# A change to a kernel

A Trainium2 kernel in raw Bass. Each change is traced through the code before it is run; then its result is given, and at the end why.

## The inputs

From the reference program:

~~~python
D_MODEL = 1024
BATCH = 1
SEQ = 1024
DEPTH = 1
RWKV_HEADS = 8
RWKV_HEAD_DIM = 64
RWKV_DIM = RWKV_HEADS * RWKV_HEAD_DIM
DECAY_LORA = 64
ICLR_LORA = 64
GATE_LORA = 128
RWKV_GN_EPS = 64e-5
FOX_HEADS = 8
FOX_HEAD_DIM = 64
FOX_DIM = FOX_HEADS * FOX_HEAD_DIM
Q_BLOCK = 128
SSM_HEADS = 16
SSM_HEAD_DIM = 64
SSM_DIM = SSM_HEADS * SSM_HEAD_DIM
SSM_GROUPS = 2
SSM_STATE = 128
CONV_WIDTH = 4
SSD_CHUNK = 128
SSM_CONV_DIM = SSM_DIM + 2 * SSM_GROUPS * SSM_STATE
NORM_EPS = 1e-5
N_BRANCHES = 3
RWKV_COLS = 3 * RWKV_DIM + DECAY_LORA + ICLR_LORA + GATE_LORA
FOX_COLS = 3 * FOX_DIM + FOX_HEADS
SSM_COLS = SSM_DIM + SSM_CONV_DIM + SSM_HEADS
GATE_COLS = N_BRANCHES * D_MODEL
OFF_FOX = RWKV_COLS
OFF_SSM = OFF_FOX + FOX_COLS
OFF_GATE = OFF_SSM + SSM_COLS
IN_COLS = OFF_GATE + GATE_COLS
N_EXPERTS = 32
N_EXPERT_GROUPS = 4
EXPERTS_PER_GROUP = N_EXPERTS // N_EXPERT_GROUPS
TOP_K = 2
D_EXPERT = 512
DISPATCH_BLOCK = 128
DEEPNORM_ALPHA = (2 * DEPTH) ** 0.25
~~~

The reference program's inputs, by name, type and shape:

~~~text
x: float32 [1, 1024, 1024]
w_in: float32 [1, 1024, 8984]
rwkv_mu: float32 [1, 1792]
rwkv_w0: float32 [1, 512]
rwkv_w_up: float32 [1, 64, 512]
rwkv_a0: float32 [1, 512]
rwkv_a_up: float32 [1, 64, 512]
rwkv_g_up: float32 [1, 128, 512]
rwkv_k_k: float32 [1, 512]
rwkv_k_a: float32 [1, 512]
rwkv_r_k: float32 [1, 512]
rwkv_gn_g: float32 [1, 512]
rwkv_gn_b: float32 [1, 512]
fox_f_bias: float32 [1, 8]
ssm_conv_w: float32 [1, 4, 1536]
ssm_conv_b: float32 [1, 1536]
ssm_dt_bias: float32 [1, 16]
ssm_a_log: float32 [1, 16]
ssm_d: float32 [1, 16]
ssm_norm_g: float32 [1, 1024]
gate_bias: float32 [1, 3, 1024]
w_br_rwkv: float32 [1, 512, 1024]
w_br_fox: float32 [1, 512, 1024]
w_br_ssm: float32 [1, 1024, 1024]
w_out: float32 [1, 1024, 1024]
ln1_g: float32 [1, 1024]
ln1_b: float32 [1, 1024]
router_w: float32 [1024, 32]
router_bias: float32 [32]
exp_w_gate: float32 [1, 32, 1024, 512]
exp_w_up: float32 [1, 32, 1024, 512]
exp_w_down: float32 [1, 32, 512, 1024]
ln2_g: float32 [1, 1024]
ln2_b: float32 [1, 1024]
~~~

## The kernel

This version passes the check below. Parts that the changes do not touch are left out, as marked.

~~~python
from contextlib import ExitStack
import numpy as np
import concourse.bass as bass
from concourse import mybir
F32 = mybir.dt.float32
F32R = mybir.dt.float32r
BF16 = mybir.dt.bfloat16
I32 = mybir.dt.int32
U32 = mybir.dt.uint32
ALU = mybir.AluOpType
ACT = mybir.ActivationFunctionType
AX = mybir.AxisListType
P = 128
D = 1024
T = 1024
KD = D // P
NT = T // P
HALF = 512
RH, HD = 8, 64
# ... lines 20 to 40 left out
GATES_IN_SI = [3 * KD - 2, 3 * KD - 1]
GATES_IN_RI, GATES_IN_RC, GATE_IN_FA, GATE_IN_RO = [KD + 5, KD + 6], [KD + 7], KD + 4, KD + 3
# ... lines 43 to 78 left out
    def __init__(self, eng, sem, per_round=0):
        self.eng, self.sem, self.n, self.base, self.per_round = eng, sem, 0, 0, per_round
    def round(self, i):
        assert self.n in (0, self.per_round) or self.base is None, (self.n, self.per_round)
        self.base, self.n = i * self.per_round, 0
# ... lines 84 to 89 left out
class Space:
# ... lines 91 to 99 left out
    def sb(self, name, shape, dt=F32):
        return self.ctx.enter_context(self.nc.sbuf_tensor(f"{self.stage}_sb_{name}", shape, dt))
    def ps(self, name, shape, dt=F32):
        return self.ctx.enter_context(self.nc.psum_tensor(f"{self.stage}_ps_{name}", shape, dt))
    def sem(self, name):
        self.sems.append(self.nc.alloc_semaphore(f"{self.stage}_{name}"))
        return self.sems[-1]
# ... lines 107 to 219 left out
            def _(sp):
                sp.dma_start(k.mats[:, 0:P], k.mats_d[:, 0:P]).then_inc(ident_in, 16)
                for t in range(NT):
                    sp.dma_start(xs[t], x_rows[t]).then_inc(x_in[t], 16)
                    if t == NT // 2:
                        sp.dma_start(w[:, :, :], k.w_tiles[T_WA]).then_inc(w_in, 16)
                sp.dma_start(k.cols[:, :], k.cols_d).then_inc(consts_in, 16)
                sp.dma_start(k.mats[:, P:], k.mats_d[:, P:RWKV_MATS]).then_inc(consts_in, 16)
                sp.dma_start(k.rwkv_mats[:, :], k.mats_d[:, RWKV_MATS:]).then_inc(consts_in, 16)
                sp.wait_ge(consts_in, 48)
            @block.gpsimd
            def _(pool):
                pool.wait_ge(w_in, 16)
                split(pool, k.next_high[:, :, :], k.next_low[:, :, :], w[:, :, :], w_rounded, 1, w_ready, w_stood)
                pool.wait_ge(w_ready, 1)
            @block.tensor
            def _(pe):
                pe.wait_ge(ident_in, 16)
                for t in range(NT):
                    pe.wait_ge(x_in[t], 16)
                    if t >= N_PS:
                        pe.wait_ge(parted, t - N_PS + 1)
                    for c in range(KD):
                        last = nc.tensor.transpose(ps[t % N_PS][:, c, :], xs[t][:, c * P:(c + 1) * P], mat(k, "ident"))
                    last.then_inc(turned, 1)
            @block.scalar
            def _(act):
                act.wait_ge(ident_in, 16)
                nc.scalar.copy(warm[:, :], k.mats[:, 0:1]).then_inc(warmed, 1)
                for t in range(NT):
                    act.wait_ge(turned, t + 1)
                    nc.scalar.copy(k.x_high[:, :, t * P:(t + 1) * P], ps[t % N_PS][:, :, :]).then_inc(rounded, 1)
                act.wait_ge(warmed, 1)
            @block.vector
            def _(dve):
                for t in range(NT):
                    at = slice(t * P, (t + 1) * P)
                    dve.wait_ge(rounded, t + 1)
                    nc.vector.tensor_tensor(k.x_low[:, :, at], ps[t % N_PS][:, :, :], k.x_high[:, :, at], ALU.subtract
                                            ).then_inc(parted, 1)
BLK = 32
PER_HEAD = P // BLK
def rwkv_inputs(nc, k):
    with Space(nc, "ri") as s:
        kx, rx, vx = (s.sb(n, [P, T]) for n in ("kx", "rx", "vx"))
        kk, sq = s.sb("kk", [P, T]), s.sb("sq", [P, T])
# ... lines 266 to 297 left out
        ahead_full = [t.rearrange("p (a c) -> p a c", a=KD) for t in (kk[:, :], sq[:, :], wa)]
# ... lines 299 to 306 left out
        with s.block() as block:
# ... lines 308 to 386 left out
            def _(pool):
                for t in range(1, len(tiles)):
                    for j in range(2):
                        w.cut(pool, t, j)
                def cut_ahead(n):
                    b = (GATE_AT + n) % 2
                    pool.wait_ge(projected, GATE_AT + n - 1)
                    pool.wait_ge(ahead_in[n], 16)
                    split(pool, w.high[b][:, :, :], w.low[b][:, :, :], ahead_full[n], ahead_rounded, n + 1, ahead_ready, w.stood)
                cut_ahead(0)
                cut_ahead(1)
                pool.wait_ge(solved, 1)
                nc.gpsimd.tensor_copy(inv_t[:, 1].rearrange("p i j -> p j i"), inv[:, 1]).then_inc(inv_turned, 1)
                cut_ahead(2)
            @block.tensor
            def _(pe):
# ... lines 403 to 441 left out
                for i in range(RT):
# ... lines 443 to 473 left out
                    both(ps_x, mat(k, "head_ones"), sq).then_inc(norm_sum, 1)
# ... lines 475 to 524 left out
            def _(act):
                def move(out, ps, t, sem):
                    nc.scalar.activation(out[:, :], flat(ps), ACT.Copy, scale=keep[:, t:t + 1]).then_inc(sem, 1)
# ... lines 528 to 544 left out
                def sigmoids(i):
# ... lines 546 to 548 left out
                    nc.scalar.activation(sg, flat(ps_x), ACT.Sigmoid, bias=col(k, "w0", i)).then_inc(sg_ready, 1)
# ... lines 550 to 552 left out
                    nc.scalar.activation(rate, flat(ps_t), ACT.Sigmoid, bias=col(k, "a0", i)).then_inc(rate_ready, 1)
# ... lines 554 to 564 left out
                for i in range(RT):
# ... lines 566 to 576 left out
                    nc.scalar.activation(sq[:, :], kk[:, :], ACT.Square).then_inc(sq_ready, 1)
                    act.wait_ge(cc_ready, i + 1)
                    nc.scalar.activation(e_pos, cc, ACT.Exp, scale=-KAPPA).then_inc(exps_ready, 1)
                    act.wait_ge(exps_ready, 4 * i + 1)
                    nc.scalar.activation(e_neg, cc, ACT.Exp, scale=KAPPA).then_inc(exps_ready, 1)
                    nc.scalar.activation(e_ex, cx, ACT.Exp, scale=-KAPPA).then_inc(exps_ready, 1)
                    nc.scalar.activation(k.decays[:, i, :], span[:, :], ACT.Exp, scale=-KAPPA).then_inc(exps_ready, 1)
# ... lines 584 to 586 left out
                    nc.scalar.activation(sq[:, :], sq[:, :], ACT.Ln).then_inc(log_ready, 1)
                    act.wait_ge(log_ready, i + 1)
                    nc.scalar.activation(sq[:, :], sq[:, :], ACT.Exp, scale=-0.5).then_inc(norm_ready, 1)
# ... lines 590 to 623 left out
                def keep_ahead(n, ps, to):
                    act.wait_ge(projected, GATE_AT + n + 1)
                    nc.scalar.activation(to, flat(ps), ACT.Sigmoid, bias=col(k, "gate_bias", ahead[n])).then_inc(ahead_kept, 1)
# ... lines 627 to 632 left out
            def _(dve):
# ... lines 634 to 645 left out
                for i in range(RT):
# ... lines 647 to 660 left out
                    ts(sq[:, :], flat(ps_x), 1e-24, None, ALU.max).then_inc(norm_floored, 1)
# ... lines 662 to 668 left out
                    then(tt(kk[:, :], kk[:, :], sq[:, :], ALU.mult))
# ... lines 670 to 710 left out
def rwkv_chunks(nc, k):
    with Space(nc, "rc") as s:
# ... lines 713 to 756 left out
        with s.block() as block:
# ... lines 758 to 937 left out
            def _(pool):
                for b in range(2):
                    for t in (x, xt):
                        nc.gpsimd.memset(t[b][:, :, :], 0.0).then_inc(zeroed[b], 1)
                with pool.Fori(1, KD + 1) as i:
                    for b in range(2):
                        w.cut(pool, 2 * i + b, b)
            @block.scalar
            def _(act):
# ... lines 947 to 977 left out
                def keep_gate(c):
# ... lines 979 to 982 left out
                    nc.scalar.activation(gate, ps_g[:, :, :].rearrange("p a b -> p (a b)"), ACT.Sigmoid,
                                         bias=col(k, "gate_bias", g)).then_inc(gate_kept, 1)
# ... lines 985 to 1002 left out
def rwkv_merge(nc, k):
    with Space(nc, "ro") as s:
        g_up = [s.sb(f"g_up{b}", [P, P]) for b in range(2)]
        yc, sq, sd = ([s.sb(f"{n}{b}", [P, T]) for b in range(2)] for n in ("yc", "sq", "sd"))
# ... lines 1007 to 1019 left out
        (bonus_loaded, summed, centered, sq_ready, squares_summed, gate_done, eps_set, log_ready, sd_ready, gated, last, o_rounded,
         o_ready, b_in, b_rounded, b_ready, b_stood, b_done, merged, stored) = (s.sem(n) for n in (
             "bonus_loaded", "summed", "centered", "sq_ready", "squares_summed", "gate_done", "eps_set", "log_ready", "sd_ready",
             "gated", "last", "o_rounded", "o_ready", "b_in", "b_rounded", "b_ready", "b_stood", "b_done", "merged", "stored"))
# ... lines 1024 to 1029 left out
        with s.block() as block:
            @block.sync
            def _(sp):
# ... lines 1033 to 1056 left out
                for i in range(KD):
# ... lines 1058 to 1060 left out
                    sp.dma_start(k.merged_d[i], k.merged[:, i, :]).then_inc(stored, 16)
                    if i + 2 < KD:
                        gates(i + 2)
                sp.wait_ge(stored, 16 * KD)
            @block.gpsimd
            def _(pool):
                pool.wait_ge(ahead_in, 16)
                split(pool, k.next_high[:, :, :], k.next_low[:, :, :], w[:, :, :], w_rounded, 1, w_ready, w_stood)
                for i in range(KD):
                    if i >= 2:
                        pool.wait_ge(b_done, i - 1)
                    pool.wait_ge(b_in, 16 * i + 16)
                    split(pool, high_b[i % 2][:, :, :], low_b[i % 2][:, :, :], w_b[:, :, :], b_rounded, i + 1, b_ready, b_stood)
                    if i == 2:
                        pool.wait_ge(w_in, 16)
                        pool.wait_ge(ahead_done, 1)
                        split(pool, k.next_high[:, :, :], k.next_low[:, :, :], w[:, :, :], w_rounded, 2, w_ready, w_stood)
                pool.wait_ge(w_ready, 2)
            @block.tensor
            def _(pe):
# ... lines 1081 to 1093 left out
                for i in range(RT):
# ... lines 1095 to 1099 left out
                    both(ps_v, mat(k, "head_ones"), sq[i % 2]).then_inc(squares_summed, 1)
# ... lines 1101 to 1123 left out
            def _(act):
# ... lines 1125 to 1128 left out
                for i in range(RT):
# ... lines 1130 to 1132 left out
                    nc.scalar.activation(sq[i % 2][:, :], yc[i % 2][:, :], ACT.Square).then_inc(sq_ready, 1)
# ... lines 1134 to 1138 left out
                    nc.scalar.activation(sd[i % 2][:, :], flat(ps_v), ACT.Ln, bias=eps[:, :], scale=1.0 / HD
                                         ).then_inc(log_ready, 1)
                    act.wait_ge(log_ready, i + 1)
                    nc.scalar.activation(sd[i % 2][:, :], sd[i % 2][:, :], ACT.Exp, scale=-0.5).then_inc(sd_ready, 1)
# ... lines 1143 to 1146 left out
                nc.scalar.activation(sq[0][:, :], flat(ps_a), ACT.Sigmoid, bias=col(k, "gate_bias", GATE_IN_RO)
                                     ).then_inc(ahead_kept, 1)
                act.wait_ge(ahead_kept, 1)
                act.dma_start(k.gates_d[GATE_IN_RO], sq[0][:, :]).then_inc(ahead_out, 16)
                act.wait_ge(ahead_out, 16)
            @block.vector
            def _(dve):
# ... lines 1154 to 1165 left out
                for i in range(RT):
# ... lines 1167 to 1170 left out
                    y, inv = yc[i % 2][:, :], sd[i % 2][:, :]
# ... lines 1172 to 1188 left out
DT_AT, SMALL = 32, 48
def fox_project(nc, k):
    with Space(nc, "fp") as s:
# ... lines 1192 to 1197 left out
        raw, ab, ln, sums = (k.room[0:SMALL, 6 + n, :] for n in range(4))
        fs, ds = slice(0, FH), slice(DT_AT, SMALL)
        carry, dt = k.room[0:SMALL, 4, :], ab[ds, :]
        bias, a_exp = s.sb("bias", [SMALL, 1]), s.sb("a_exp", [SMALL, 1])
# ... lines 1202 to 1208 left out
        stored = [s.sem(f"stored{b}") for b in range(2)]
# ... lines 1210 to 1212 left out
        (a_ready, dt_ready, cums_ready, grown, tok_done, tok_copied, row_ready, end_done, dec_arg, dec_ready) = (
            s.sem(n) for n in ("a_ready", "dt_ready", "cums_ready", "grown", "tok_done", "tok_copied", "row_ready",
# ... lines 1215 to 1222 left out
        with s.block() as block:
            @block.sync
            def _(sp):
                sp.dma_start(w_small[:, :, :], k.w_small).then_inc(small_loaded, 16)
                sp.wait_ge(cleared, 2)
                sp.dma_start(bias[fs, :], k.f_bias).then_inc(bias_in, 16)
                sp.dma_start(bias[ds, :], k.dt_bias).then_inc(bias_in, 16)
                sp.dma_start(a_exp[ds, :], k.a_log).then_inc(bias_in, 16)
                for b in range(2):
                    sp.sem_inc(stored[b], 32)
                def store(t, b):
                    sp.wait_ge(parted, t + 3)
                    for n, part in ((0, qk_high), (1, qk_low)):
                        sp.dma_start(qk_d[n, bass.ds(t, 1)].rearrange("a p s -> (a p) s"), part[b][:, :].bitcast(F32)).then_inc(stored[b], 16)
# ... lines 1237 to 1246 left out
                for b in range(2):
                    sp.wait_ge(stored[b], 32 + 32 * pairs)
                sp.wait_ge(cums_ready, 1)
                sp.dma_start(k.ssm_c[0], sums[ds, :]).then_inc(cums_stored, 16)
                sp.wait_ge(grown, 1)
                sp.dma_start(k.ssm_c[1], ln[ds, :]).then_inc(cums_stored, 16)
# ... lines 1253 to 1288 left out
            def _(act):
                def keep_high(n):
                    act.wait_ge(projected, n + 3)
                    act.wait_ge(stored[n % 2], 32 * (n // 2) + 32)
                    nc.scalar.activation(qk_high[n % 2][:, :], ps[n % 2][:, :, :].rearrange("p a b -> p (a b)"), ACT.Copy,
                                         scale=HD ** -0.5 if n < pairs else 1.0).then_inc(copied, 1)
                keep_high(0)
                act.wait_ge(raw_done, 1)
                nc.scalar.activation(ln[:, :], ab[:, :], ACT.Exp).then_inc(log_done, 1)
                act.wait_ge(log_done, 1)
                nc.scalar.activation(ln[:, :], ln[:, :], ACT.Ln, bias=1.0).then_inc(log_done, 1)
# ... lines 1300 to 1304 left out
                nc.scalar.activation(ln[ds, :], sums[ds, :], ACT.Exp).then_inc(grown, 1)
# ... lines 1306 to 1315 left out
            def _(pool):
                pool.wait_ge(small_loaded, 16)
                split(pool, high_small[:, :, :], low_small[:, :, :], w_small[:, :, :], rounded, 1, small_ready, stood)
                w.cut(pool, 1, 1)
                for t in range(2, 2 * pairs):
                    w.cut(pool, t, t % 2)
                    if t in (4, 6):
                        at = slice((t - 4) // 2 * KD // 2, (t - 2) // 2 * KD // 2)
                        pool.wait_ge(v_loaded, 16)
                        split(pool, high_v[:, at, :], low_v[:, at, :], w_v[:, at, :], rounded, t // 2, v_ready, stood)
                w.cut(pool, 2 * pairs, 0)
                pool.wait_ge(w.ready, 2 * pairs + 2)
            @block.vector
            def _(dve):
# ... lines 1330 to 1332 left out
                v.memset(bias[:, :], 0.0).then_inc(cleared, 1)
                v.memset(a_exp[:, :], 0.0).then_inc(cleared, 1)
                v.tensor_copy(last_row[:, :], mat(k, "ident")[:, P - 1:P].to_broadcast([P, P])).then_inc(row_ready, 1)
                def keep_low(n):
                    dve.wait_ge(copied, n + 1)
                    dve.wait_ge(stored[n % 2], 32 * (n // 2) + 32)
# ... lines 1339 to 1346 left out
                link(v.tensor_scalar(raw[:, :], ps_s[0:SMALL, :, :].rearrange("p a b -> p (a b)"), bias[:, :], None, ALU.add))
# ... lines 1348 to 1350 left out
                v.scalar_tensor_tensor(dt, raw[ds, :], 0.0, ln[ds, :], ALU.max, ALU.add).then_inc(dt_ready, 1)
# ... lines 1352 to 1357 left out
                link(v.tensor_tensor(raw[fs, :], raw[fs, :], ln[fs, :], ALU.subtract))
# ... lines 1359 to 1373 left out
def fox_attend(nc, k):
    with Space(nc, "fa") as s:
# ... lines 1376 to 1406 left out
        with s.block() as block:
            @block.sync
            def _(sp):
                sp.wait_ge(consts, 6)
                def load(h, b):
                    def part(n, at):
                        return k.fox_qk[n, bass.ds(at, 1)].rearrange("o d s -> (o d) s")
                    for to, src in ((q_both[b][0:HD, :], part(0, h)), (q_both[b][HD:P, :], part(1, h)),
                                    (k_high[b][0:HD, :], part(0, h + FH)), (k_high[b][HD:P, :], part(0, h + FH)),
                                    (q_high[b][0:HD, :], part(0, h)), (k_low[b][0:HD, :], part(1, h + FH)),
                                    (q_high[b][HD:HD + 2, :], k.fox_c[:, bass.ds(h, 1)].rearrange("n o s -> (n o) s")),
                                    (k_low[b][HD + 2:HD + 4, :], k.fox_c[:, bass.ds(h, 1)].rearrange("n o s -> (n o) s"))):
                        sp.dma_start(to.bitcast(F32), src).then_inc(loaded[b], 16)
                load(0, 0)
                load(1, 1)
                with sp.Fori(1, FH // 2) as r:
                    for b in range(2):
                        sp.wait_ge(scored, NT * (2 * r + b - 1))
                        load(2 * r + b, b)
# ... lines 1426 to 1492 left out
            def _(act):
# ... lines 1494 to 1496 left out
                nc.scalar.activation(gate, ps_t[:, :, :].rearrange("p c t -> p (c t)"), ACT.Sigmoid,
                                     bias=col(k, "gate_bias", GATE_IN_FA)).then_inc(gate_kept, 1)
# ... lines 1499 to 1504 left out
                def head(h, b):
                    for i in range(NT):
# ... lines 1507 to 1514 left out
                        nc.scalar.activation(p[i % 2][:, 0:n], ps_s[i % 2][:, 0:n], ACT.Exp, bias=neg_max[i % 2][:, :],
# ... lines 1516 to 1521 left out
            def _(pool):
                pool.wait_ge(loaded[1], 128)
                pool.wait_ge(gate_out, 16)
                pool.dma_start(w[:, :, :], k.w_tiles[T_GATE + KD]).then_inc(w_in, 16)
                pool.wait_ge(w_in, 16)
                split(pool, k.next_high[:, :, :], k.next_low[:, :, :], w[:, :, :], w_rounded, 1, w_ready, w_stood)
                pool.wait_ge(w_ready, 1)
# ... lines 1529 to 1534 left out
                nc.vector.tensor_scalar(far[:, :], mat(k, "before"), NEG, None, ALU.mult).then_inc(consts, 1)
# ... lines 1536 to 1578 left out
def ssm_inputs(nc, k):
    with Space(nc, "si") as s:
# ... lines 1581 to 1598 left out
        with s.block() as block:
            @block.sync
            def _(sp):
                w.start(sp)
                for t in range(1, NCONV):
                    w.load(sp, k, t, t + T_XBC)
                for n, g in enumerate(GATES_IN_SI):
                    w.load(sp, k, NCONV + n, T_GATE + g)
                w.load(sp, k, NCONV + 2, T_Z)
# ... lines 1608 to 1633 left out
            def _(act):
# ... lines 1635 to 1656 left out
                nc.scalar.activation(out[0][:, :], ps[0][:, :, :].rearrange("p a b -> p (a b)"), ACT.Sigmoid,
                                     bias=col(k, "gate_bias", GATES_IN_SI[0])).then_inc(gate_kept, 1)
# ... lines 1659 to 1681 left out
            def _(dve):
# ... lines 1683 to 1698 left out
                def scale(t):
# ... lines 1700 to 1706 left out
                scale(0)
                with dve.Fori(1, ST // 2) as i:
                    for b in range(2):
                        body(2 * i + b, b, True)
                        scale(2 * i + b - 1)
                body(ST, 0, True)
                scale(ST - 1)
                for t in range(ST + 1, NCONV):
                    body(t, t % 2, True)
def ssm_mix(nc, k):
    PAIRS, PER = SH // 2, ST // SG
    with Space(nc, "sm") as s:
        lm = [k.mixer_oT[:, b, :].rearrange("p (c t) -> p c t", t=P) for b in range(2)]
        grow = k.mixer_oT[:, 2, :]
# ... lines 1721 to 1729 left out
        (grow_in, cb_done, cb_masked, xd_ready, arg_ready, l_ready, m_ready, d_done, st_ready, carried_done,
         carried_grown, diag_done, y_taken, grow_added, z_done, silu_done, gated, squared, acc_added, summed, root_done,
         inv_done, normed, eps_set, link_s) = (s.sem(n) for n in (
             "grow_in", "cb_done", "cb_masked", "xd_ready", "arg_ready", "l_ready", "m_ready", "d_done", "st_ready",
             "carried_done", "carried_grown", "diag_done", "y_taken", "grow_added", "z_done", "silu_done", "gated", "squared",
             "acc_added", "summed", "root_done", "inv_done", "normed", "eps_set", "link_s"))
# ... lines 1736 to 1742 left out
        with s.block() as block:
            @block.sync
            def _(sp):
# ... lines 1746 to 1750 left out
                def growth(i):
                    if i >= 1:
                        sp.wait_ge(grow_added, i)
                    for n in range(2):
                        sp.dma_start(grow[n * HD:(n + 1) * HD, :], k.ssm_c[1, 2 * i + n:2 * i + n + 1, :].partition_broadcast(HD)
# ... lines 1756 to 1773 left out
            def _(pe):
# ... lines 1775 to 1820 left out
                def sums(g):
                    pe.wait_ge(acc_added, (PER - 2) * (g + 1))
                    pe.wait_ge(squared, PER * (g + 1))
# ... lines 1824 to 1843 left out
            def _(act):
# ... lines 1845 to 1848 left out
                def silu(i):
                    act.wait_ge(z_done, i + 1)
                    if i >= 1:
                        j = (i - 1) % PER
                        if j == 0:
                            act.wait_ge(squared, i)
# ... lines 1855 to 1861 left out
                def square(i):
                    act.wait_ge(gated, i + 1)
                    if i == PER:
                        act.wait_ge(normed, PER)
                    to = acc if i % PER == 0 else zs
                    nc.scalar.activation(to[:, :], y(i), ACT.Square).then_inc(squared, 1)
                def root(g):
                    act.wait_ge(summed, g + 1)
                    nc.scalar.activation(acc[:, :], flat(ps_d), ACT.Ln, bias=eps[:, :], scale=1.0 / (PER * P)
                                         ).then_inc(root_done, 1)
                    act.wait_ge(root_done, g + 1)
                    nc.scalar.activation(acc[:, :], acc[:, :], ACT.Exp, scale=-0.5).then_inc(inv_done, 1)
                nc.scalar.activation(zs[:, :], flat(ps_z), ACT.Sigmoid, bias=col(k, "gate_bias", GATES_IN_SI[1])
# ... lines 1875 to 1888 left out
            def _(pool):
# ... lines 1890 to 1894 left out
                def add(i):
                    if i % PER in (1, 2):
                        pool.wait_ge(squared, i + 1)
# ... lines 1898 to 1911 left out
            def _(dve):
# ... lines 1913 to 1946 left out
                def grown(i):
                    dve.wait_ge(carried_done, i + 1)
                    dve.wait_ge(grow_in, 32 * i + 32)
                    v.tensor_tensor(grow[:, P:T], grow[:, P:T], flat(ps_f)[:, P:T], ALU.mult).then_inc(carried_grown, 1)
                def take(i):
# ... lines 1952 to 1955 left out
                    v.tensor_tensor(y(i)[:, P:T], y(i)[:, P:T], grow[:, P:T], ALU.add).then_inc(grow_added, 1)
# ... lines 1957 to 1960 left out
                def norm(g):
                    dve.wait_ge(inv_done, g + 1)
                    dve.wait_ge(squared, PER * (g + 1))
                    for j in range(PER):
                        t = PER * g + j
                        v.scalar_tensor_tensor(y(t), y(t), col(k, "norm_g", t), acc[:, :], ALU.mult, ALU.mult).then_inc(normed, 1)
# ... lines 1967 to 1970 left out
                for i in range(PAIRS):
                    grown(i)
# ... lines 1973 to 1983 left out
                dve.wait_ge(normed, PER)
                dve.wait_ge(grow_added, PAIRS)
def merge_branch(nc, k, n, made):
    n_c, at, o = RT, n * RT, k.mixer_oT
    with Space(nc, f"mg{n}") as s:
# ... lines 1989 to 1997 left out
        g_done, b_done, g_ready, merged, termed, summing, before_in, stored = (s.sem(m) for m in (
            "g_done", "b_done", "g_ready", "merged", "termed", "summing", "before_in", "stored"))
# ... lines 2000 to 2010 left out
        with s.block() as block:
            @block.sync
            def _(sp):
# ... lines 2014 to 2024 left out
                with sp.Fori(0, KD) as i:
                    sp.wait_ge(merged, i + 3)
                    sp.dma_start(k.merged_d[bass.ds(i, 1)].rearrange("a p t -> (a p) t"), tile_of(k.merged, i)
                                 ).then_inc(stored, 16)
                sp.wait_ge(stored, 16 * KD)
            @block.gpsimd
            def _(pool):
                def cut(i, b):
                    if 1 <= i < n_own:
                        w.cut(pool, i, b)
                    pool.wait_ge(b_done, i + 1)
                    pool.wait_ge(b_in, i * 16 + 16)
                    split(pool, high_b[b][:, :, :], low_b[b][:, :, :], w_b[:, :, :], b_rounded, i + 1, b_ready, b_stood)
                tiles(pool, cut)
                pool.wait_ge(g_done, n_own + 2)
                w.cut(pool, n_own, 0)
                pool.wait_ge(w.ready, n_own + 2)
# ... lines 2042 to 2061 left out
            def _(act):
# ... lines 2063 to 2066 left out
                def sigmoid(i, b):
# ... lines 2068 to 2071 left out
                    nc.scalar.activation(gate, flat(ps_g[b]), ACT.Sigmoid, bias=col(k, "gate_bias", i + n * KD)
# ... lines 2073 to 2103 left out
def merge_ssm(nc, k):
    gates = [k.mixer_oT[:, c, :] for c in range(RT)] + [k.ssm[:, ST + c, :] for c in range(NCONV - ST)]
    with Space(nc, "mg2") as s:
# ... lines 2107 to 2110 left out
        y_gated, y_squared, squares_summed, root_done, inv_done, normed, eps_set = (s.sem(m) for m in (
            "y_gated", "y_squared", "squares_summed", "root_done", "inv_done", "normed", "eps_set"))
# ... lines 2113 to 2118 left out
        with s.block() as block:
            @block.sync
            def _(sp):
                w.start(sp)
                for i in range(1, n_own):
                    w.load(sp, k, i, T_GATE + 2 * KD + i)
                for i in range(KD):
                    if i == KD - 2:
                        sp.dma_start(k.w_out_first, k.w_out[:, 0:2, :]).then_inc(k.w_out_in, 16)
                    sp.wait_ge(w.ready, n_own + i + 1)
                    sp.dma_start(w.full[:, :, :], k.w_br[i, :, 2 * RT:2 * RT + ST, :]).then_inc(w.loaded, 16)
            @block.gpsimd
            def _(pool):
                for t in range(1, n_own + KD):
                    w.cut(pool, t, t % 2)
# ... lines 2134 to 2165 left out
            def _(act):
# ... lines 2167 to 2173 left out
                nc.scalar.activation(k.ssm_acc[:, :], flat(ps[3]), ACT.Ln, bias=eps[:, :], scale=1.0 / (PER * P)
                                     ).then_inc(root_done, 1)
                act.wait_ge(root_done, 1)
                nc.scalar.activation(k.ssm_acc[:, :], k.ssm_acc[:, :], ACT.Exp, scale=-0.5).then_inc(inv_done, 1)
                for i in range(n_own):
                    act.wait_ge(used, i + 3)
                    nc.scalar.activation(gates[i], flat(ps[i % 4]), ACT.Sigmoid, bias=col(k, "gate_bias", 2 * KD + i)
                                         ).then_inc(gate_kept, 1)
                    if i == n_own - 2:
                        act.wait_ge(used, n_own + 2)
                        act.wait_ge(normed, PER)
# ... lines 2185 to 2187 left out
            def _(dve):
# ... lines 2189 to 2192 left out
                for t in range(PER, ST):
                    nc.vector.scalar_tensor_tensor(k.ssm[:, t, :], k.ssm[:, t, :], col(k, "norm_g", t), k.ssm_acc[:, :],
                                                   ALU.mult, ALU.mult).then_inc(normed, 1)
                dve.wait_ge(normed, PER)
# ... lines 2197 to 2213 left out
def layer_norm(nc, dve, link, r, out, ln, mv, stats, sd, halves, stood, aggregated, wait_root):
    v = nc.vector
    link(v.bn_stats(stats[:, 0, :], r[:, 0:HALF]))
    v.bn_stats(stats[:, 1, :], r[:, HALF:D]).then_inc(halves, 1)
# ... lines 2218 to 2220 left out
    link(v.scalar_tensor_tensor(r[:, :], r[:, :], mv[:, 0:1], ln[:, 0, :], ALU.subtract, ALU.mult))
    wait_root()
    link(v.reciprocal(sd[:, :], sd[:, :]))
    return v.scalar_tensor_tensor(out, r[:, :], sd[:, :], ln[:, 1, :], ALU.mult, ALU.add)
def choose_experts(nc, k, link, bias, grids, rows, lo, hi):
# ... lines 2226 to 2240 left out
    link(tt(sel, k.aff[:, lo:hi, :], bias[:, :].unsqueeze(1).to_broadcast([P, n_t, E]), ALU.add))
# ... lines 2242 to 2254 left out
def out_project(nc, k):
    with Space(nc, "op") as s:
        w = s.sb("w", [P, KD - 2, D])
        w_parts = [k.w_out_first] + [w[:, 2 * n:2 * n + 2, :] for n in range(KD // 2 - 1)]
        w_high, w_low = (s.sb(n, [P, KD, D], F32R) for n in ("w_high", "w_low"))
        high, low = ([s.sb(f"{n}{b}", [P, KD, P], F32R) for b in range(2)] for n in ("high", "low"))
        r = [s.sb(f"r{b}", [P, D]) for b in range(2)]
        x1 = [s.sb(f"x1{b}", [P, D]) for b in range(2)]
        ln = s.sb("ln", [P, 2, D])
        w_r, b_r = s.sb("w_r", [P, KD, E]), s.sb("b_r", [P, E])
        xt = [s.sb(f"xt{b}", [P, KD, P]) for b in range(2)]
        stats, mv, sd, eps = s.sb("stats", [P, 2, 6]), s.sb("mv", [P, 2]), s.sb("sd", [P, 1]), s.sb("eps", [P, 1])
# ... lines 2267 to 2274 left out
        stored = [s.sem(f"stored{b}") for b in range(2)]
# ... lines 2276 to 2288 left out
        with s.block() as block:
            @block.sync
            def _(sp):
                for b in range(2):
                    sp.sem_inc(stored[b], 16)
                for n in range(1, KD // 2):
                    sp.dma_start(w_parts[n], k.w_out[:, 2 * n:2 * n + 2, :]).then_inc(w_in[n], 16)
                for n in range(2):
                    sp.dma_start(ln[:, n, :], k.ln1[n:n + 1, :].partition_broadcast(P)).then_inc(ln_in, 16)
# ... lines 2298 to 2301 left out
                def store(t, b):
                    sp.wait_ge(x1_ready, t + 3)
                    sp.dma_start(x1_rows[bass.ds(t, 1)].rearrange("a p d -> (a p) d"), x1[b][:, :]).then_inc(stored[b], 16)
# ... lines 2305 to 2312 left out
                for b in range(2):
                    sp.wait_ge(stored[b], 16 + 8 * NT)
            @block.gpsimd
            def _(pool):
                def round_off(t, b):
                    pool.wait_ge(projected, t + 1)
                    nc.gpsimd.tensor_copy(high[b][:, :, :], k.merged[:, :, bass.ts(t, P)]).then_inc(high_ready, 1)
                tiles(pool, round_off)
# ... lines 2321 to 2372 left out
            def _(act):
# ... lines 2374 to 2381 left out
                def root(t):
                    act.wait_ge(aggregated, t + 1)
                    nc.scalar.activation(sd[:, :], mv[:, 1:2], ACT.Sqrt, bias=eps[:, :]).then_inc(root_done, 1)
# ... lines 2385 to 2421 left out
            def _(dve):
# ... lines 2423 to 2439 left out
                def norm(t, b):
# ... lines 2441 to 2447 left out
                    dve.wait_ge(stored[b], (t - b) * 8 + 16)
                    dve.wait_ge(turned, t + 1)
                    layer_norm(nc, dve, link, r[b], x1[b][:, :], ln, mv, stats, sd, halves, stood, (aggregated, 1, t + 1),
# ... lines 2451 to 2473 left out
        before = s.sb("before", [P, NT + 1, E])
# ... lines 2475 to 2547 left out
            def _(pe):
                mm = nc.tensor.matmul
                pe.wait_ge(picked, 2)
                mm(ps_count[:, 0:E], mat(k, "ones"), before[:, NT, :], start=True, stop=True).then_inc(counted, 1)
                mm(ps_rank[:, :, :], mat(k, "before"), both[:, :, :], start=True, stop=False)
                mm(ps_rank[:, :, :], mat(k, "ones"), before[:, 0:NT, :], start=False, stop=True).then_inc(ranked, 1)
                for n in range(IDLE_PRODUCTS):
                    mm(ps_idle[:, :], mat(k, "ident"), k.mats[:, 0:HALF], start=True, stop=True)
                for j in range(2):
                    pe.wait_ge(listed, j + 1)
                    for n in range(NT):
                        m = mm(ps_slots[:, 0:N_LISTED], at_place[:, j, n, :], in_block[:, j, n, :], start=(n + j == 0),
                               stop=(n + j == NT))
                m.then_inc(slots_done, 1)
            @block.gpsimd
            def _(pool):
                for b in range(2):
                    nc.gpsimd.memset(k.xb[b][:, :], 0.0).then_inc(cleared, 1)
                pool.wait_ge(cleared, 2)
            @block.scalar
            def _(act):
                for part in range(3):
                    for h in range(2):
                        load_expert(act, k, 0, part, h)
                for part in range(2):
                    for h in range(2):
                        act.wait_ge(k.landing[part][h], 16)
                        nc.scalar.copy(part_half(k.high[part], h), part_half(k.landed[part], h)).then_inc(high_done, 1)
                act.wait_ge(high_done, 4)
# ... lines 2577 to 2585 left out
def experts(nc, k):
    with Space(nc, "ex") as s:
# ... lines 2588 to 2591 left out
        y = [s.sb(f"y{b}", [P, D]) for b in range(2)]
# ... lines 2593 to 2611 left out
        with s.block() as block:
            @block.sync
            def _(sp):
# ... lines 2615 to 2627 left out
                for n, to in enumerate(X1_LANDED):
# ... lines 2629 to 2631 left out
                    sp.dma_start(k.landed[to][:, :].rearrange("p (t d) -> p t d", d=D), k.x1_d[n * HALF:(n + 1) * HALF, :].rearrange(
                        "(t p) d -> p t d", p=P)).then_inc(k.x1_in[n], 16)
                sp.wait_ge(low_ready[LAST_DOWN], 2 * E + 2)
                for n, row in ((0, k.ln2[0:1, :]), (1, k.ln2[1:2, :])):
                    sp.dma_start(k.landed[LAST_DOWN][:, n * D:(n + 1) * D], row.partition_broadcast(P)).then_inc(k.x1_in[2], 16)
# ... lines 2637 to 2666 left out
            def _(pe):
# ... lines 2668 to 2694 left out
                def down(e, b):
                    pe.wait_ge(h_low_ready, e + 2)
                    pe.wait_ge(y_kept, e + 1)
                    for half in range(2):
                        for c in range(FF):
                            if half == 0 and c % (FF // 2) == 0:
                                pe.wait_ge(low_ready[2], 2 * e + 1 + c // (FF // 2))
                            m = product(e, b, 2, ps_y[:, half, :], ht, c, c * D + half * HALF, FF)
# ... lines 2703 to 2719 left out
                for half in range(2):
                    for c in range(FF):
                        m = product(E - 2, 0, 2, ps_y[:, half, :], ht, c, c * D + half * HALF, FF)
# ... lines 2723 to 2727 left out
                for half, ps in ((0, ps_g), (1, ps_u)):
                    for c in range(FF):
                        m = product(E - 1, 1, LAST_DOWN, ps[:, :], last_ht, c, c * D + half * HALF, FF)
                    m.then_inc(last_done, 1)
            @block.scalar
            def _(act):
# ... lines 2734 to 2784 left out
                nc.scalar.copy(y[1][:, HALF:D], ps_u[:, :]).then_inc(last_kept, 1)
# ... lines 2786 to 2847 left out
def overflow_experts(nc, k):
    with Space(nc, "ov") as s:
        w_g, w_u, w_d = s.sb("w_g", [P, KD, DE]), s.sb("w_u", [P, KD, DE]), s.sb("w_d", [P, FF, D])
        xb, idx, row, w_idx = k.xb[0], s.sb("idx", [P, 1], U32), s.sb("row", [P, 1], U32), s.sb("w_idx", [P, 1], U32)
        xt, gate, h, ht = s.sb("xt", [P, KD, P]), s.sb("gate", [P, DE]), s.sb("h", [P, DE]), s.sb("ht", [P, FF, P])
        y = s.sb("y", [P, D])
        ps_x, ps_y = s.ps("x", [P, KD, P]), s.ps("y", [P, 2, HALF])
        ps_g, ps_u, ps_h = s.ps("g", [P, DE]), s.ps("u", [P, DE]), s.ps("h", [P, FF, P])
        (idx_ready, loaded, x_turned, x_copied, gu_done, silu_done, h_ready, h_turned, h_copied, d_done, y_kept, stored,
         idx_stood) = (
            s.sem(n) for n in ("idx_ready", "loaded", "x_turned", "x_copied", "gu_done", "silu_done", "h_ready", "h_turned",
                               "h_copied", "d_done", "y_kept", "stored", "idx_stood"))
# ... lines 2860 to 2871 left out
        with s.block() as block:
            @block.gpsimd
            def _(pool):
                def body(j):
                    nc.gpsimd.tensor_copy(idx[:, :], k.slot_token[:, bass.ds(j + E, 1)]).then_inc(idx_ready, 1)
                    nc.gpsimd.tensor_copy(row[:, :], k.slot_row[:, bass.ds(j + E, 1)]).then_inc(idx_ready, 1)
                    nc.gpsimd.tensor_copy(w_idx[:, :], k.over_rows[:, bass.ds(j, 1)]).then_inc(idx_ready, 1)
                    wait_apart(pool, idx_ready, 3 * j + 3, idx_stood)
                    pool.indirect_dma_start(xb[:, :], None, k.x1_d, bass.IndirectOffsetOnAxis(ap=idx[:, :], axis=0),
                                            bounds_check=T - 1, oob_is_err=False).then_inc(loaded, 16)
                    for w, src in ((w_g, rows[0]), (w_u, rows[1]), (w_d, rows[2])):
                        pool.indirect_dma_start(w[:, :, :].rearrange("p k f -> p (k f)"), None, src,
                                                bass.IndirectOffsetOnAxis(ap=w_idx[:, :], axis=0)).then_inc(loaded, 16)
                    wait_apart(pool, y_kept, j + 1, idx_stood)
                    pool.indirect_dma_start(k.y_rows, bass.IndirectOffsetOnAxis(ap=row[:, :], axis=0), y[:, :], None,
                                            bounds_check=2 * T - 1, oob_is_err=False).then_inc(stored, 16)
                    pool.wait_ge(stored, 16 * j + 16)
                blocks(pool, body)
# ... lines 2890 to 2897 left out
                    pe.wait_ge(x_copied, j + 1)
                    for w, ps in ((w_g, ps_g), (w_u, ps_u)):
                        for c in range(KD):
                            m = mm(ps[:, :], xt[:, c, :], w[:, c, :], start=(c == 0), stop=(c == KD - 1))
                        m.then_inc(gu_done, 1)
                    pe.wait_ge(h_ready, j + 1)
                    for c in range(FF):
                        m = nc.tensor.transpose(ps_h[:, c, :], h[:, c::FF], mat(k, "ident"))
                    m.then_inc(h_turned, 1)
                    pe.wait_ge(h_copied, j + 1)
                    for half in range(2):
                        for c in range(FF):
                            m = mm(ps_y[:, half, :], ht[:, c, :], w_d[:, c, half * HALF:(half + 1) * HALF], start=(c == 0),
                                   stop=(c == FF - 1))
                    m.then_inc(d_done, 1)
                blocks(pe, body)
            @block.scalar
            def _(act):
                def body(j):
                    act.wait_ge(x_turned, j + 1)
                    nc.scalar.copy(xt[:, :, :], ps_x[:, :, :]).then_inc(x_copied, 1)
                    act.wait_ge(gu_done, 2 * j + 1)
                    nc.scalar.activation(gate[:, :], ps_g[:, :], ACT.Silu).then_inc(silu_done, 1)
                blocks(act, body)
            @block.vector
            def _(dve):
                def body(j):
                    dve.wait_ge(silu_done, j + 1)
                    dve.wait_ge(gu_done, 2 * j + 2)
                    nc.vector.tensor_tensor(h[:, :], gate[:, :], ps_u[:, :], ALU.mult).then_inc(h_ready, 1)
                    dve.wait_ge(h_turned, j + 1)
                    nc.vector.tensor_copy(ht[:, :, :], ps_h[:, :, :]).then_inc(h_copied, 1)
                    dve.wait_ge(d_done, j + 1)
                    nc.vector.tensor_copy(y[:, :], ps_y[:, :, :].rearrange("p a b -> p (a b)")).then_inc(y_kept, 1)
                blocks(dve, body)
def combine(nc, k):
    with Space(nc, "cb") as s:
        x1 = [k.landed[n][:, :].rearrange("p (t d) -> p t d", d=D) for n in X1_LANDED]
        ln = k.landed[LAST_DOWN][:, :].rearrange("p (t d) -> p t d", d=D)
        y1, y2 = (s.sb(n, [P, NT, D]) for n in ("y1", "y2"))
        r, res, sq = ([s.sb(f"{n}{b}", [P, D]) for b in range(2)] for n in ("r", "res", "sq"))
# ... lines 2939 to 2944 stand in the diff
        (weights_ready, weighted, summed, mean_ready, squared, root_done, inv_ready, scaled, normed, eps_set) = (s.sem(n) for n in (
            "weights_ready", "weighted", "summed", "mean_ready", "squared", "root_done", "inv_ready", "scaled", "normed", "eps_set"))
        out_rows = k.out.rearrange("a (n p) d -> (a n) p d", p=P)
        IDLE_PRODUCTS = 16
        with s.block() as block:
            @block.sync
            def _(sp):
                for t in range(NT):
                    for n, y in ((0, y1), (1, y2)):
                        sp.dma_start(y[:, t, :], k.y_rows[n * T + t * P:n * T + (t + 1) * P, :]).then_inc(y_in[t], 16)
                for t in range(NT):
                    sp.wait_ge(normed, t + 1)
                    sp.dma_start(out_rows[t], res[t % 2][:, :]).then_inc(stored[t % 2], 16)
                for b in range(2):
                    sp.wait_ge(stored[b], 8 * NT)
            @block.tensor
            def _(pe):
                for n in range(IDLE_PRODUCTS):
                    nc.tensor.matmul(ps[1][:, 1, :], k.high[n % 3][:, 0:P], k.high[n % 3][:, 0:HALF], start=True, stop=True)
                for t in range(NT):
                    pe.wait_ge(weights_ready, 2 * t + 2)
                    pe.wait_ge(y_in[t], 32)
                    if t >= 2:
                        pe.wait_ge(summed, t - 1)
                    for half in range(2):
                        at = slice(half * HALF, (half + 1) * HALF)
                        for n, y in ((0, y1), (1, y2)):
                            m = nc.tensor.matmul(ps[t % 2][:, half, :], diag[t % 2][n][:, :], y[:, t, at], start=(n == 0), stop=(n == 1))
                    m.then_inc(weighted, 1)
            @block.scalar
            def _(act):
                act.wait_ge(eps_set, 1)
                def weights(t):
                    if t >= 2:
                        act.wait_ge(weighted, t - 1)
# ... lines 2980 to 3001 stand in the diff
                v.memset(eps[:, :], LN_EPS).then_inc(eps_set, 1)
                def join(t):
                    b = t % 2
# ... lines 3005 to 3034 stand in the diff
            a["x"], a["mats_d"], a["cols_d"], a["w_tiles"])
        self.w_fox_v, self.w_small, self.rwkv_w_up, self.rwkv_a_up, self.rwkv_g_up = (
            a["w_fox_v"], a["w_small"], a["rwkv_w_up"], a["rwkv_a_up"], a["rwkv_g_up"])
        self.f_bias, self.dt_bias, self.a_log, self.w_br, self.w_out = (
            a["f_bias"], a["dt_bias"], a["a_log"], a["w_br"], a["w_out"])
        self.ln1, self.ln2, self.router_w, self.router_b, self.exp_gate = (
            a["ln1"], a["ln2"], a["router_w"], a["router_b"], a["exp_gate"])
        self.exp_up, self.exp_down, self.out = (
            a["exp_up"], a["exp_down"], a["out"])
def trunk(nc, aps, stages=None):
    k = Trunk(aps)
    with ExitStack() as ctx:
        def sb(name, shape, dt=F32):
            return ctx.enter_context(nc.sbuf_tensor(name, shape, dt))
        k.mats = sb("mats", [P, RWKV_MATS])
        k.cols = sb("cols", [P, N_COLS])
        k.aff, k.sel = sb("aff", [P, NT, E]), sb("sel", [P, NT, E])
        k.gates = sb("gates", [P, NT, 2])
        k.chosen = [mat(k, "before_or_at", NT * E).rearrange("p (n e) -> p n e", e=E), k.sel[:, :, :]]
        k.slot_token, k.slot_row = (sb(n, [P, N_BLOCKS], U32) for n in ("slot_token", "slot_row"))
        k.over_rows = sb("over_rows", [P, 16], U32)
        k.unused = sb("unused", [P, 16], I32)
        early = ctx.enter_context(ExitStack())
        room = early.enter_context(nc.sbuf_tensor("room", [P, NCONV - SG, T], F32))
        def scratch(name, shape):
            return nc.dram_tensor(name, shape, F32, kind="Internal").ap()
        k.chunk_ch = scratch("chunk_ch", (NT, P, RT, 4, P))
        k.chunk_tok = scratch("chunk_tok", (3, NT, P, RT, P))
        k.bonus_d, k.gates_d = scratch("bonus_d", (RT, P, T)), scratch("gates_d", (3 * KD, P, T))
        k.blocks_d = scratch("blocks_d", (3, NT * RH * PER_HEAD, BLK * BLK))
        k.fox_qk = scratch("fox_qk", (2, 2 * FH, HD, T))
        k.fox_c = scratch("fox_c", (2, FH, T))
        k.ssm_c = scratch("ssm_c", (2, SH, T))
        k.merged_d = scratch("merged_d", (KD, P, T))
        k.x1_d = scratch("x1_d", (T, D))
        k.y_rows = scratch("y_rows", (2 * T, D))
        def run(*every):
            for stage in every:
                if stages is None or stage.__name__ in stages:
                    stage(nc, k)
        with ExitStack() as mixers:
            def mixer_sb(name, shape, dt=F32):
                return mixers.enter_context(nc.sbuf_tensor(name, shape, dt))
# ... lines 3078 to 3103 left out
        with ExitStack() as landing:
            k.xb = [landing.enter_context(nc.sbuf_tensor(f"xb{n}", [P, D], F32)) for n in range(2)]
            k.landed = [landing.enter_context(nc.sbuf_tensor(f"landed{n}", [P, KD * DE], F32)) for n in range(3)]
            k.high = [landing.enter_context(nc.sbuf_tensor(f"high{n}", [P, KD * DE], F32R)) for n in range(3)]
            k.landing = [[landing.enter_context(nc.semaphore(f"landing{n}{h}")) for h in range(2)] for n in range(3)]
            k.x1_in = [landing.enter_context(nc.semaphore(f"x1_in{n}")) for n in range(3)]
            run(route, experts, overflow_experts, combine)
def lay_out(inputs):
# ... lines 3112 to 3129 left out
    return {
# ... lines 3131 to 3135 left out
        "w_small": rows(np.concatenate([w_in[:, fox + 1536:fox + 1544], np.zeros((D, 24), np.float32),
# ... lines 3137 to 3148 left out
def kernel(**inputs):
# ... lines 3150 to 3154 left out
    aps["out"] = nc.dram_tensor("out", (1, T, D), F32, kind="ExternalOutput").ap()
# ... lines 3156 to 3158 left out
~~~

## The check

Each version is built for the chip and then run in the instruction-level simulator with its race detector on. The run must end, and the outputs must be finite and agree with the reference within bounds. A version can fail by a data race, a semaphore race, a deadlock, NaN or inf, wrong values, a read of memory that it has not written, or a refusal by the build. The simulator fills memory that was never written with NaN and refuses most reads of bytes that still belong to an earlier tile.

## Change 1, to the kernel above

~~~diff
--- before.py
+++ after.py
@@ -2939,6 +2939,8 @@
         diag = [[s.sb(f"diag{b}{n}", [P, P]) for n in range(2)] for b in range(2)]
         total, less, spread, sd = ([s.sb(f"{n}{b}", [P, 1]) for b in range(2)] for n in ("total", "less", "spread", "sd"))
         eps = s.sb("eps", [P, 1])
+        even, shift = sq, [s.sb(f"shift{b}", [P, 1]) for b in range(2)]
+        shifted, evened, grown = (s.sem(n) for n in ("shifted", "evened", "grown"))
         ps = [s.ps(f"t{b}", [P, 2, HALF]) for b in range(2)]
         stored = [s.sem(f"stored{b}") for b in range(2)]
         y_in = [s.sem(f"y_in{t}") for t in range(NT)]
@@ -2980,22 +2982,42 @@
                     for n in range(2):
                         nc.scalar.activation(diag[t % 2][n][:, :], mat(k, "ident"), ACT.Copy, scale=k.gates[:, t, n:n + 1]
                                              ).then_inc(weights_ready, 1)
+                def even_out(t):
+                    b = t % 2
+                    act.wait_ge(shifted, t + 1)
+                    if t >= 2:
+                        act.wait_ge(normed, t - 1)
+                    nc.scalar.activation(even[b][:, :], r[b][:, :], ACT.Identity, bias=shift[b][:, :], scale=sd[b][:, :]
+                                         ).then_inc(evened, 1)
                 weights(0)
                 weights(1)
                 for t in range(NT):
                     b = t % 2
+                    if t >= 1:
+                        even_out(t - 1)
                     act.wait_ge(mean_ready, t + 1)
                     if t >= 2:
                         act.wait_ge(root_done, t - 1)
+                        act.wait_ge(normed, t - 1)
                     nc.scalar.activation(sq[b][:, :], r[b][:, :], ACT.Square, bias=less[b][:, :], accum_out=spread[b][:, :]
                                          ).then_inc(squared, 1)
                     act.wait_ge(squared, t + 1)
                     if t >= 2:
-                        act.wait_ge(normed, t - 1)
+                        act.wait_ge(evened, t - 1)
                     nc.scalar.activation(sd[b][:, :], spread[b][:, :], ACT.Sqrt, bias=eps[:, :], scale=1.0 / D
                                          ).then_inc(root_done, 1)
                     if t + 2 < NT:
                         weights(t + 2)
+                even_out(NT - 1)
+            @block.gpsimd
+            def _(pool):
+                pool.wait_ge(k.x1_in[2], 32)
+                for t in range(NT):
+                    b = t % 2
+                    pool.wait_ge(grown, t + 1)
+                    if t >= 2:
+                        pool.wait_ge(stored[b], 16 * (t // 2))
+                    nc.gpsimd.tensor_tensor(res[b][:, :], even[b][:, :], ln[:, 1, :], ALU.add).then_inc(normed, 1)
             @block.vector
             def _(dve):
                 v = nc.vector
@@ -3005,30 +3027,30 @@
                     dve.wait_ge(k.x1_in[t // 4], 16)
                     dve.wait_ge(weighted, t + 1)
                     if t >= 2:
-                        dve.wait_ge(normed, t - 1)
+                        dve.wait_ge(evened, t - 1)
                     v.scalar_tensor_tensor(r[b][:, :], x1[t // 4][:, t % 4, :], ALPHA, ps[b][:, :, :].rearrange("p a b -> p (a b)"),
                                            ALU.mult, ALU.add, accum_out=total[b][:, :]).then_inc(summed, 1)
                     dve.wait_ge(summed, t + 1)
                     v.tensor_scalar(less[b][:, :], total[b][:, :], -1.0 / D, None, ALU.mult).then_inc(mean_ready, 1)
                 def norm(t):
                     b = t % 2
-                    dve.wait_ge(squared, t + 1)
-                    v.scalar_tensor_tensor(r[b][:, :], r[b][:, :], less[b][:, :], ln[:, 0, :], ALU.add, ALU.mult
-                                           ).then_inc(scaled, 1)
                     dve.wait_ge(root_done, t + 1)
                     v.reciprocal(sd[b][:, :], sd[b][:, :]).then_inc(inv_ready, 1)
                     dve.wait_ge(inv_ready, t + 1)
-                    dve.wait_ge(scaled, t + 1)
-                    if t >= 2:
-                        dve.wait_ge(stored[b], 16 * (t // 2))
-                    v.scalar_tensor_tensor(res[b][:, :], r[b][:, :], sd[b][:, :], ln[:, 1, :], ALU.mult, ALU.add
-                                           ).then_inc(normed, 1)
+                    v.tensor_tensor(shift[b][:, :], less[b][:, :], sd[b][:, :], ALU.mult).then_inc(shifted, 1)
+                def grow(t):
+                    b = t % 2
+                    dve.wait_ge(evened, t + 1)
+                    v.tensor_tensor(even[b][:, :], even[b][:, :], ln[:, 0, :], ALU.mult).then_inc(grown, 1)
                 dve.wait_ge(k.x1_in[2], 32)
                 join(0)
                 for t in range(NT):
                     if t + 1 < NT:
                         join(t + 1)
                     norm(t)
+                    if t >= 1:
+                        grow(t - 1)
+                grow(NT - 1)
 class Trunk:
     def __init__(self, a):
         self.x, self.mats_d, self.cols_d, self.w_tiles = (
~~~

### Trace

1. The diff, hunk by hunk.
   - Allocations: `even` becomes a second name for `sq` (two [P, D] tiles). `shift` adds two [P, 1] tiles. The semaphores `shifted`, `evened`, `grown` are new.
   - ACT: `even_out(t)` writes `even[b]` from `r[b]`, `shift[b]`, `sd[b]`. The Square gains a wait on `normed`, and the Sqrt waits on `evened` instead of `normed`.
   - Pool: a new block adds `ln[:, 1, :]` to `even[b]`, writes `res[b]`, increments `normed`, and takes over the `stored` wait.
   - DVE `join`: waits `evened` instead of `normed`.
   - DVE `norm`: loses both wide operations and the waits on `squared`, `scaled` and `stored`. It gains the `shift` product.
   - DVE `grow`: new, in place on `even[b]`. The main loop runs `grow(t - 1)` after `norm(t)`, with a last `grow(NT - 1)`.

2. Arithmetic. Before: ((r + less) * ln0) * (1/sd) + ln1. After: r * inv + less * inv, then times ln0, then plus ln1. At the time `even_out` reads `sd[b]`, does it hold the root or its inverse? `shifted` is incremented by the product issued after `dve.wait_ge(inv_ready, t + 1)`, so `shifted >= t + 1` implies that the reciprocal has landed. The values agree apart from fp32 rounding; nothing is scaled twice.

3. Operand legality. `ACT.Identity` takes `bias=shift[b]` and `scale=sd[b]`, both [P, 1] fp32 in SBUF. The Trainium skill's ScalarE page gives scale and bias as immediates or [128,1] pointer operands, and lists identity among the cheap functions. The Pool `tensor_tensor` reads `even` and `ln` and writes `res`, all SBUF, so the rule that GpSimd cannot touch PSUM is not met. The DVE products have SBUF inputs that all start at partition 0. `Identity` does not write an accumulator. All are legal.

4. Trips on ACT and DVE, searched for a cycle.
   - t = 0: ACT issues weights 0 and 1, then Square(0) after `mean_ready >= 1`, Sqrt(0), and weights(2) after `weighted >= 1`. DVE does join(0), join(1), then norm(0) on `root_done >= 1`, giving `shifted` = 1.
   - t = 1: ACT runs even_out(0) on `shifted >= 1`, then Square(1) on `mean_ready >= 2`, Sqrt(1), weights(3). DVE join(2) waits `evened >= 1` (met) and `weighted >= 3`; PE needs `weights_ready >= 6` from weights(2), already issued by ACT at t = 0, and `summed >= 1`. Then norm(1) and grow(0) follow.
   - t = 2: ACT runs even_out(1) on `shifted >= 2`, then Square(2) on `mean_ready >= 3` and `normed >= 1`. Can `normed` reach 1? grow(0) needs `evened >= 1` and follows norm(1), which needs only Sqrt(1). Pool add(0) needs `grown >= 1` and no store wait. So it can.

5. General trip and the last. At t = 5, even_out(4) needs `shifted >= 5` and `normed >= 3`. norm(4) follows join(5), which needs `evened >= 4` from even_out(3) at ACT trip 4, and `weighted >= 6`, from weights(5) at ACT trip 3. Square(5) needs `normed >= 4`, hence grow(3), which DVE runs in its trip 4 after norm(4). Pool add(3) needs `stored[1] >= 16`, the store of tile 1, which sp issues at `normed >= 2`. At the end, ACT does Square(7), Sqrt(7), even_out(7) on `shifted >= 8`; DVE does norm(7), grow(6), grow(7). Pool add(7) needs `stored[1] >= 48`, the stores of tiles 1, 3 and 5. No wait points to later work of its own chain; no deadlock.

6. The shared tile `sq`/`even`. Its accesses for one b, in order, are Square(t), even_out(t), grow(t), add(t), Square(t + 2).
   - Does even_out(t) overtake Square(t) on ACT? `act.wait_ge(squared, t + 1)` stands between them.
   - grow(t) waits `evened >= t + 1`; add(t) waits `grown >= t + 1`.
   - Square(t + 2) waits `normed >= t + 1`, which add(t) supplies. For t + 2 = 2 that is `normed >= 1`, exactly add(0).
   Without this wait the unused squares would land on the normalized tile. The added line closes that question.

7. `r[b]` and `less[b]` under the weaker `join` wait. join(t) overwrites them after `evened >= t - 1`, so even_out(t - 2) is complete. That instruction was issued after `squared >= t - 1` (Square's reads of `r` and `less`) and after `shifted >= t - 1` (the product's read of `less`). No later reader of `r` remains, because both old wide operations are removed. `total[b]` is read by the operation that raises `mean_ready`, which ACT awaited before Square(t - 2). For t = 2, `evened >= 1` covers tile 0. Closed.

8. `sd[b]`, `shift[b]`, `spread[b]`. Sqrt(t) writes `sd[b]` after `evened >= t - 1`: even_out(t - 2) has read it, and the reciprocal and product of t - 2 precede that. norm(t) overwrites `shift[b]` after `root_done >= t + 1`, which is behind Sqrt(t), hence behind even_out(t - 2). Square(t) rewrites `spread[b]` after `root_done >= t - 1`. The product reads `less[b]` on the engine that wrote it, and the Trainium skill's VectorE page warns that DRAIN does not make that read safe. However, `root_done >= t + 1` sits behind ACT's wait on `mean_ready >= t + 1`, so completion is established. No hazard remains.

9. `res[b]` and `ln`. add(t) writes `res[b]` after `stored[b] >= 16 * (t // 2)`: at t = 2 that is 16, the store of tile 0, and at t = 7 it is 48. Is an intermediate count ambiguous because two stores share `stored[b]`? The next store of that b needs add(t), which itself waits for the full earlier count, so only one is in flight. sp reads `res` after `normed >= t + 1`. Pool and DVE each wait `k.x1_in[2] >= 32`, the two `ln2` loads, before reading `ln`.

10. Pool cores and counts. The Trainium skill's GPSIMD page warns that consecutive Pool instructions are no barrier between cores. add(t) reads nothing that another add wrote, and the rewrite of `res[b]` is behind a store that waited on `normed`. Every increment of `normed` now comes from Pool alone, and of `evened` from ACT alone, so no wait can be met by two sources. The final increments are all awaited: `shifted` 8 by ACT, `evened` 8 by DVE, `grown` 8 by Pool, `normed` 8 by sp, and `inv_ready` 8 by DVE. `scaled` is left unused: no wait on it survives.

11. Removed waits. norm no longer waits `squared`, but `root_done >= t + 1` implies it. The `scaled` wait guarded only the removed write of `r`. The `stored` wait moved with the write of `res`.

12. Space and names. Growth is two 4-byte-per-partition tiles plus any padding, so no sum is needed. `sq` is bound before `even`, and `shift0` and `shift1` are not among the printed tile names of this stage. How `Space` retires semaphores is left out.

13. Weighing. No step ended in a fault. The riskiest new access is Square(t) writing scratch into the tile that now carries the output; the added `act.wait_ge(normed, t - 1)` closes it. The next is join's earlier rewrite of `r` and `less`, closed by `evened`. The forecast is that the version passes, with the remaining doubt in builder details that are not printed.

Verdict before the run: it passes the check (chance of passing: 91 in 100).

### Result

The version passed the check. It also gave the right result on a Trainium2 chip.

## Why change 1 passed

A near version was refused by the build:

~~~text
AssertionError: ran out of SBUF while allocating tensor cb_sb_even1 (dt.float32[128, 1024]); need 4096B, have 3456B (base=225888, top=229344)
  line 3097, in run: stage(nc, k)
  line 2942, in combine: even, shift = ([s.sb(f"{n}{b}", [P, D if n == "even" else 1]) for b in range(2)] for n in ("even", "shift"))
  line 2942, in <genexpr>: even, shift = ([s.sb(f"{n}{b}", [P, D if n == "even" else 1]) for b in range(2)] for n in ("even", "shift"))
  line 101, in sb: return self.ctx.enter_context(self.nc.sbuf_tensor(f"{self.stage}_sb_{name}", shape, dt))
~~~

From that version to this one:

~~~diff
--- before.py
+++ after.py
@@ -2940,5 +2940,5 @@
         total, less, spread, sd = ([s.sb(f"{n}{b}", [P, 1]) for b in range(2)] for n in ("total", "less", "spread", "sd"))
         eps = s.sb("eps", [P, 1])
-        even, shift = ([s.sb(f"{n}{b}", [P, D if n == "even" else 1]) for b in range(2)] for n in ("even", "shift"))
+        even, shift = sq, [s.sb(f"shift{b}", [P, 1]) for b in range(2)]
         shifted, evened, grown = (s.sem(n) for n in ("shifted", "evened", "grown"))
         ps = [s.ps(f"t{b}", [P, 2, HALF]) for b in range(2)]
@@ -2987,5 +2987,5 @@
                     act.wait_ge(shifted, t + 1)
                     if t >= 2:
-                        act.wait_ge(grown, t - 1)
+                        act.wait_ge(normed, t - 1)
                     nc.scalar.activation(even[b][:, :], r[b][:, :], ACT.Identity, bias=shift[b][:, :], scale=sd[b][:, :]
                                          ).then_inc(evened, 1)
@@ -2999,4 +2999,5 @@
                     if t >= 2:
                         act.wait_ge(root_done, t - 1)
+                        act.wait_ge(normed, t - 1)
                     nc.scalar.activation(sq[b][:, :], r[b][:, :], ACT.Square, bias=less[b][:, :], accum_out=spread[b][:, :]
                                          ).then_inc(squared, 1)
@@ -3041,6 +3042,4 @@
                     b = t % 2
                     dve.wait_ge(evened, t + 1)
-                    if t >= 2:
-                        dve.wait_ge(normed, t - 1)
                     v.tensor_tensor(even[b][:, :], even[b][:, :], ln[:, 0, :], ALU.mult).then_inc(grown, 1)
                 dve.wait_ge(k.x1_in[2], 32)
~~~

The change holds although `even` is only a second name for `sq`. For one `b`, the order must be Square(t), `even_out(t)`, `grow(t)`, Pool's add(t), Square(t + 2). The place easiest to break is Square(t + 2), whose discarded squares land on the tile that Pool still reads. The added `act.wait_ge(normed, t - 1)` before the Square holds it until that add has finished. The rule is from the code: a tile may be rewritten only after its last reader, and here Pool's increment of `normed` marks that reader.

The near version gave `even` its own two [P, D] tiles, 8192 bytes per partition. The build stopped at `cb_sb_even1`: "need 4096B, have 3456B". With the first tile's 4096 added back, 7552 bytes were free, 640 short for the pair alone. The line `even, shift = sq, [...]` prevents this; only the two [P, 1] tiles are new, and the aliasing in turn makes the wait before the Square necessary.

That version also held `act.wait_ge(grown, t - 1)` before `even_out`. `grown` shows that the product is done, not that Pool's add has read the tile; by the printed waits, that read was likely unordered with the rewrite (not run, as the build stopped). The passing version waits on `normed`.

The trace in hindsight. The forecast was right. Step 6 decided it: it followed the shared tile through all five accesses and closed the reuse with the wait on `normed` before the Square. Step 12 took the growth as small without a total. The build's acceptance settles that it fits, and the near version's message gives 7552 free bytes per partition before its first `even` tile. The same step left open how `Space` retires semaphores; the pass settles that the version builds and runs, but not how the left-out lines do it. The run on the chip also gave the right result.

To carry over. When a change reuses a scratch tile to save SBUF, check that the next scratch write is ordered after the tile's last reader on another engine, here by `normed` from Pool, and not only after its last writer, shown by `grown`.
